# A change to a kernel

A Trainium2 kernel in raw Bass. Each change is traced through the code before it is run; then its result is given, and at the end why.

## The inputs

From the reference program:

~~~python
D_MODEL = 1024
BATCH = 1
SEQ = 256
DEPTH = 2
HEAD_DIM = 64
N_DIFF_HEADS = 4
DIFF_V_DIM = 2 * HEAD_DIM
DIFF_QK = N_DIFF_HEADS * 2 * HEAD_DIM
DIFF_WIDTH = N_DIFF_HEADS * DIFF_V_DIM
N_FOX_HEADS = 8
FOX_WIDTH = N_FOX_HEADS * HEAD_DIM
N_BUCKETS = 32
MAX_DISTANCE = 128
Q_BLOCK = 128
N_KEYS = 128
N_EXPERTS = N_KEYS * N_KEYS
PEER_HEADS = 8
PEER_TOPK = 16
PEER_QDIM = 256
PEER_HALF = PEER_QDIM // 2
TOKEN_BLOCK = 128
EPS = 1e-6
IN_SIZES = (DIFF_QK, DIFF_QK, DIFF_WIDTH, FOX_WIDTH, FOX_WIDTH, FOX_WIDTH, N_FOX_HEADS, D_MODEL, D_MODEL)
IN_WIDTH = sum(IN_SIZES)
CTX_LEN = 256
GRID_W = 64
N_MOD = 9
D_FF = 2816
FNET_GROUPS = 4
FNET_GROUP_DIM = 128
FNET_DIM = FNET_GROUPS * FNET_GROUP_DIM
NA_HEADS = 8
NA_HEAD_DIM = 64
NA_DIM = NA_HEADS * NA_HEAD_DIM
NA_KH = 8
NA_KW = 16
AB_IN_DIM = FNET_DIM + 3 * NA_DIM
AB_OUT_DIM = FNET_DIM + NA_DIM
MLA_HEADS = 8
MLA_NOPE = 128
MLA_ROPE = 64
MLA_V = 128
MLA_Q_RANK = 384
MLA_KV_RANK = 128
ROPE_BASE = 10000.0
def setup_inputs(seed=0):
    out = dict(first_inputs(seed))
    for name, value in second_inputs(seed + 1).items():
        if name != "x":
            out[name + "_2"] = value
    return out
def setup_inputs(seed=0):
    import zlib
    import numpy as np
    out = dict(_drawn_inputs(seed))
    spreads = {}
    factors = {'b_forget': 2.676,
     'diff_subln_g': 4.432,
     'norm2_g': 6.366,
     'final_norm_g': 2.815,
     'norm_g_2': 8.0,
     'ab_rpb_2': 8.0,
     'mla_g_q_2': 8.0,
     'mla_g_kv_2': 26.296,
     'final_g_2': 7.883}
    for name, (base, spread) in spreads.items():
        noise = np.random.default_rng([zlib.crc32(name.encode()), seed]).standard_normal(out[name].shape)
        drawn = base * np.exp(spread * noise) if base else spread * noise
        out[name] = __import__('jax').numpy.asarray(drawn.astype(out[name].dtype))
    for name, factor in factors.items():
        out[name] = (out[name] * factor).astype(out[name].dtype)
    return out
~~~

## The kernel

This version passes the check below. Parts that the changes do not touch are left out, as marked.

~~~python
import math
from contextlib import ExitStack
import numpy as np
import concourse.bass as bass
from concourse import mybir
F32 = mybir.dt.float32
F32R = mybir.dt.float32r
U32 = mybir.dt.uint32
ALU = mybir.AluOpType
ACT = mybir.ActivationFunctionType
AX = mybir.AxisListType.X
P = 128
D = 1024
KD = D // P
S = 256
NB = S // P
# ... lines 17 to 19 left out
NH = 8
# ... lines 21 to 45 left out
for _L in range(DEPTH):
    PLAN += [(f"{n}{_L}", f"{n}{_L}", c, False) for n, c in (
        ("vv", 8), ("dq", 4), ("dk", 4), ("fq", 4), ("fk", 4), ("gt", 16), ("mo", 8), ("ou", 8), ("wq", 16))]
# ... lines 49 to 103 left out
    for L in range(DEPTH):
        last = [-1] * (PR + 2)
# ... lines 106 to 117 left out
        return False
    if Q == QUADS - 1:
        return s % 2 == 0
    if L == 0:
        return s != 1 if Q < QUADS // 2 and Q % 2 == 0 else s % 2 == 0
    return s % 2 == 0 if Q < QUADS // 2 or Q % 2 == 0 else s == 2
def pe_sums(L, p):
    return sum(on_pe(0, i) for i in range(PAIRS * L)) + sum(on_pe(L, i) for i in range(p))
def dve_sums(L, p):
    return PAIRS * L + p - pe_sums(L, p)
def route_at(b, h):
    return PH * b + h
def scored_at(b, h):
    return 2 * b + h if h < EARLY_HEADS else 2 * h + b
def program(nc, io, place):
    with ExitStack() as ctx:
        sem = lambda name: ctx.enter_context(nc.semaphore(name))
        def sb(stack, name, shape, dt=F32):
            return stack.enter_context(nc.sbuf_tensor(name, shape, dt))
        bank = [ctx.enter_context(nc.psum_tensor(f"bank{i}", [P, 512], F32)) for i in range(8)]
        first, raw_before, split_before, order = {}, {}, {}, []
        n_raw = n_split = 0
        for name, src, n, split in PLAN:
            first[name], raw_before[name], split_before[name] = len(order), n_raw, n_split
            for t in range(n):
# ... lines 143 to 148 stand in the diff
        unit_done = sem("unit_done")
        n_sq, n_tok, n_tr, n_eva, n_evd, t_ready = (sem(n) for n in (
            "norm_squares", "norm_scaled", "norm_transposed", "norm_evac_low", "norm_evac_high", "t_ready"))
        pj_ev, v_eva, v_evd = sem("proj_evac"), sem("v_evac_act"), sem("v_evac_dve")
        ff_mm, fg_d, fg_a, cum_mm, cT_ev = (sem(n) for n in (
            "forget_mm", "forget_dve", "forget_act", "cumsum_mm", "cumsum_evac"))
        lam_d, lam_a = sem("lambda_dve"), sem("lambda_act")
        ada_full = [sem(f"ada_full{i}") for i in range(4)]
        silu_done, ada_used, mod_d = sem("cond_silu"), sem("ada_used"), sem("mods_dve")
        a_lg, a_mt, a_ex, a_rc, a_wt, a_tr, a_cp, a_pv, a_out = (sem(n) for n in (
            "att_logits", "att_max", "att_exp", "att_recip", "att_weights", "att_transposed", "att_copied",
            "att_values", "att_out"))
        ds_sq, ds_r, ds_n, ds_tr, dT_ev = (sem(n) for n in (
            "subln_squares", "subln_rstd", "subln_scaled", "subln_transposed", "subln_evac"))
        sig_done, mg_d, ou_first, xo = sem("gate_sigmoid"), sem("merge_dve"), sem("out_first_block"), sem("x_after_attention")
        c_rows = sem("forget_rows")
        vv_first, wq_half, wq_half_ev = sem("v_first_block"), sem("query_first_block"), sem("query_first_block_evac")
        wq_ev, sc_mm, sc_ev = sem("query_evac"), sem("scores_mm"), sem("scores_evac")
        rt, rt_fin, rt_exp, idx_ready = sem("route_dve"), sem("route_gates"), sem("route_exp"), sem("idx_ready")
        pair_full = [sem(f"pair_full{i}") for i in range(PR + 2)]
        dots_done, gelu_done, w_done, dg_done, vp_done, vd_done, xg = (sem(n) for n in (
            "dots_done", "gelu_done", "weights_done", "diag_done", "sums_pe", "sums_dve", "x_after_peer"))
        c_sq, c_st, c_rs, c_ap, c_hd = (sem(n) for n in (
            "ctx_squares", "ctx_stat", "ctx_rstd", "ctx_applied", "ctx_h"))
        c_sg, c_gt, c_f, c_res = (sem(n) for n in ("ctx_sigmoid", "ctx_gated", "ctx_f", "ctx_residual"))
        ab_ev, ab_v, ab_f1, ab_f1c, ab_f2, ab_y = (sem(n) for n in (
            "ab_evac", "ab_v_evac", "fft_channels", "fft_channels_evac", "fft_tokens", "fft_evac"))
        kv_ev, kv_d = sem("ctx_kv_evac"), sem("ctx_kv_normed")
        warm_src = sem("idle_matmul_source")
# ... lines 178 to 184 left out
        hT = sb(ctx, "hT", [P, KD, S])
# ... lines 186 to 194 left out
        qkT = sb(block1, "qkT", [P, 24, S])
        xc = sb(block1, "xc", [P, KD, S])
        x = sb(block1, "x", [P, NB, D])
        one = {n: sb(block1, n + "_sb", list(io[n].shape)) for n in (
            "norm1_g", "norm2_g", "final_norm_g", "subln_g", "lam", "keysT", "iota16")}
        biases = sb(block1, "biases", [P, 2 * D])
        one["relb"] = biases[:, 0:4 * S].rearrange("p (h t) -> p h t", t=S)
        one["causal"] = biases[:, 4 * S:5 * S]
        one["tri"] = biases[:, 5 * S:7 * S].rearrange("p (b t) -> p b t", t=S)
        one["w_ff"] = biases[:, 1792:1920].rearrange("p (l k h) -> p l k h", l=DEPTH, k=KD)
        fg = biases[:, 1920:1984].rearrange("p (a t) -> p a t", a=4)
        one["b_forget"] = biases[:, 1984:2000].rearrange("p (l h) -> p l h", l=DEPTH)
# ... lines 207 to 238 left out
        sc0 = qkT[:, 16:24, :].rearrange("p h (two n) -> p h two n", two=2)
# ... lines 240 to 242 left out
        cT = oneh[0:NH, :, :, :].rearrange("p a b c -> p (a b c)")[:, 0:S]
        f_c = qkT
        x_warm, tdft_tile = qkT[:, 23, :], keep["tdft"][:, 0, 0, :]
# ... lines 246 to 256 left out
        def mm_unit(pe, name, t, out, act_T):
            w = slot(pe, name, t)
            for k in range(KD):
                last = pe.matmul(out, w[:, k * P:(k + 1) * P], act_T[:, k, :], start=(k == 0), stop=(k == KD - 1))
            last.then_inc(unit_done, 1)
# ... lines 262 to 268 left out
        def att_copy(act, J, nt, tb0):
# ... lines 270 to 272 left out
            act.activation(pt[:, J % 2, 0:nt * P], bank[tb0 + J % 2][:, 0:nt * P], ACT.Copy).then_inc(a_cp, 1)
# ... lines 274 to 295 left out
                src = pr[:, J % 2, cols] if biased else bank[lb + J % 2][:, cols]
                last = act.activation(pr[:, J % 2, cols], src, ACT.Exp, bias=stat[:, J % 2, m:m + 1],
                                      scale=-1.0 if biased else 1.0, accum_out=stat[:, J % 2, 4 + m:5 + m])
            last.then_inc(a_ex, 1)
        def att_weights(dve, J, g, nk, mix=None):
            dve.wait_ge(a_ex, J + 1)
            rc = stat[:, J % 2, 8:8 + g]
            dve.reciprocal(rc, stat[:, J % 2, 4:4 + g]).then_inc(a_rc, 1)
            dve.wait_ge(a_rc, 2 * J + 1)
            p0 = pr[:, J % 2, 0:nk]
            p1 = pr[:, J % 2, nk:2 * nk] if g == 2 else None
            if mix is not None:
                dve.tensor_scalar(p1, p1, rc[:, 1:2], mix, ALU.mult, ALU.mult).then_inc(a_rc, 1)
                dve.wait_ge(a_rc, 2 * J + 2)
                dve.scalar_tensor_tensor(out=p0, in0=p0, scalar=rc[:, 0:1], in1=p1, op0=ALU.mult,
                                         op1=ALU.add).then_inc(a_wt, 1)
            elif g == 2:
                dve.tensor_scalar(p0, p0, rc[:, 0:1], None, ALU.mult).then_inc(a_rc, 1)
                dve.tensor_scalar(p1, p1, rc[:, 1:2], None, ALU.mult).then_inc(a_wt, 1)
            else:
                dve.sem_inc(a_rc, 1)
                dve.tensor_scalar(p0, p0, rc[:, 0:1], None, ALU.mult).then_inc(a_wt, 1)
        def sync(sp):
            for b in range(NB):
                sp.dma_start(x[:, b, :], io["x"][:, b, :]).then_inc(x_in[b], 16)
            for u, (row, split, value) in enumerate(order):
# ... lines 322 to 328 stand in the diff
                if u >= RING:
# ... lines 330 to 336 stand in the diff
            if i == PR:
                return att[:, :, :, :].rearrange("p a b c -> p (a b c)")
            return biases[:, :] if L else ctxKV[:, :]
        def spare_read(eng, i):
            p = last_in(0, i)
            if on_pe(0, p):
                eng.wait_ge(vp_done, pe_sums(0, p) + 1)
            else:
                eng.wait_ge(vd_done, dve_sums(0, p) + 1)
        def gpsimd(pool):
            for L in range(DEPTH):
                if L:
                    pool.wait_ge(xg, 4 * L)
                else:
                    for b in range(NB):
                        pool.wait_ge(x_in[b], 16)
                for i, (layer, t, _) in enumerate(ADA[L]):
                    u = ADA_AT[L] + i
                    if i >= 4:
                        pool.wait_ge(ada_used, ada_products(u - 3))
                    pool.dma_start(ada_w[u % 4], io["ada"][layer * NMOD * KD + t]).then_inc(ada_full[u % 4], 16)
                for p in range(PAIRS):
                    N, b = PAIRS * L + p, p // SLOTS
                    if p % TOPK == 0:
                        pool.wait_ge(idx_ready, 16 * L + p // TOPK + 1)
                    place_, _, before = PLACES[N]
                    if before < 0 and place_ >= PR - 1:
                        pool.wait_ge(unit_done, used(f"ou{L}", 7))
                    if before >= 0:
                        if on_pe(L, before):
                            pool.wait_ge(vp_done, pe_sums(L, before) + 1)
                        else:
                            pool.wait_ge(vd_done, dve_sums(L, before) + 1)
                    pool.indirect_dma_start(
                        out=pair_at(L, place_), out_offset=None, in_=io[f"expert_uv{L}"],
                        in_offset=bass.IndirectOffsetOnAxis(ap=idx[:, b, p % SLOTS:p % SLOTS + 1], axis=0)
                    ).then_inc(pair_full[place_], 16)
            late_loads(pool)
        def pair_rows(eng, L, p, v):
            place_, turn, _ = PLACES[PAIRS * L + p]
            eng.wait_ge(pair_full[place_], 16 * turn)
            return pair_at(L, place_)[:, v * D:(v + 1) * D]
        def pe_transposes(pe, z, b):
            if z % 2:
                pe.wait_ge(xo, 4 * (z // 2) + 2 * b + 2)
            else:
                pe.wait_ge(n_tok, z + b + 1)
            src = x[:, b, :] if z % 2 else n_place(z, b)
            for c in range(2):
                for k in range(4):
                    last = pe.transpose(bank[n_bank(z, b) + c][:, k * P:(k + 1) * P],
                                        src[:, (c * 4 + k) * P:(c * 4 + k + 1) * P], ident[:])
                last.then_inc(n_tr, 1)
# ... lines 390 to 403 stand in the diff
            return 2 * hp if m else 20 + hp
        def pe_filler(pe, L, f):
            name, t = (f"fq{L}", f) if f < 4 else (f"fk{L}", f - 4) if f < 8 else (f"gt{L}", f - 8)
            if f >= 2:
                pe.wait_ge(pj_ev, 32 * L + 8 + f - 1)
            if f == 3:
                pe.wait_ge(cT_ev, L + 1)
            mm_unit(pe, name, t, bank[6 + f % 2][:, 0:S], hT)
        def pe_logits1(pe, L, n):
            J = JOBS1[L] + n
            b = n // 4 % 2
            nk = (b + 1) * P
            if J >= 2:
                pe.wait_ge(a_ex, J - 1)
            if n < 8:
                hh = n % 4
                if n == 0:
                    pe.wait_ge(pj_ev, 32 * L + 8)
                    pe.wait_ge(fg_d, 6 * L + 2)
                for m in range(2):
                    last = pe.matmul(bank[J % 2][:, m * nk:(m + 1) * nk], qkT[:, 2 * hh + m, b * P:(b + 1) * P],
                                     qkT[:, 16 + hh, 0:nk], start=True, stop=True)
            else:
                hp = n % 4
                pe.wait_ge(pj_ev, 32 * L + 12 + hp + 1)
                pe.wait_ge(c_rows, 64 * (L + 1))
                for m in range(2):
                    last = pe.matmul(bank[J % 2][:, m * nk:(m + 1) * nk], qkT[:, 8 + 2 * hp + m, b * P:(b + 1) * P],
                                     qkT[:, fox_k(hp, m), 0:nk], start=True, stop=True)
# ... lines 433 to 461 left out
        def pe_scores(pe, L, h, b):
# ... lines 463 to 468 left out
            for c in range(2):
                last = pe.matmul(score_bank(b, h)[:, c * P:(c + 1) * P], qkT[:, 2 * h + c, b * P:(b + 1) * P],
                                 one["keysT"][:, L, c, :], start=True, stop=True)
            last.then_inc(sc_mm, 1)
        def pe_out(pe, L, b, ks):
            for k in ks:
# ... lines 475 to 480 left out
                if b:
                    last.then_inc(unit_done, 1)
            if b == 0:
                last.then_inc(ou_first, 1)
        def pe_query_half(pe, L, t, b):
# ... lines 486 to 496 left out
            for k in range(KD):
                last = pe.matmul(bank[4 + t % 2][:, b * P:(b + 1) * P], w[:, k * P:(k + 1) * P], hT[:, k, b * P:(b + 1) * P],
                                 start=(k == 0), stop=(k == KD - 1))
            last.then_inc(unit_done if b else wq_half, 1)
# ... lines 501 to 517 left out
        def pe_ffn_ctx(pe, F, n_in, n_out):
            for j in range(UPS):
# ... lines 520 to 524 left out
                if j < 44:
                    mm_unit(pe, f"cup{F}", j, bank[2 + 2 * (m % 3) + j % 2][:, 0:S], hT)
                yield
            res = (0, 2, 3)[F]
            for j in range(TAIL):
                if j < 22:
# ... lines 531 to 539 left out
                    last.then_inc(unit_done, 1)
# ... lines 541 to 549 left out
        def pe_ab(pe):
            u, q, y = f_c[:, 0:4, :], f_c[:, 4:12, :], f_c[:, 12:20, :]
            for j in range(AB_STEPS):
                if j < 12:
# ... lines 554 to 557 left out
                    mm_unit(pe, "cabi", j, bank[4 + j % 2][:, 0:S], hT)
# ... lines 559 to 572 left out
                if 0 <= i < 4:
# ... lines 574 to 576 left out
                    for kk in range(2):
                        for b in range(NB):
                            last = pe.matmul(bank[6 + b][:, :], hT[:, 2 * i + kk, b * P:(b + 1) * P],
                                             w[:, kk * 512:(kk + 1) * 512], start=(i == 0 and kk == 0), stop=(i == 3 and kk == 1))
                    last.then_inc(unit_done, 1)
# ... lines 582 to 605 left out
                if 0 <= st < 8:
# ... lines 607 to 610 left out
                    mm_unit(pe, "cabo", st, bank[4 + st % 2][:, 0:S], y)
# ... lines 612 to 623 left out
        def pe_ctx_kv(pe):
            pe.wait_ge(c_hd, 40)
            for t in range(2):
                mm_unit(pe, "ckv", t, bank[4 + t][:, 0:S], hT)
                yield
            pe.wait_ge(kv_ev, 3)
            pe.matmul(bank[6][:, 0:S], ones[:, 2, :], gs[:, 2, :], start=True, stop=True).then_inc(c_st, 1)
            yield
        def pe_ctx(pe, L):
            if L == 0:
                yield from pe_first_norm(pe, 0)
                yield from pe_ffn_ctx(pe, 0, 0, 1)
                yield from pe_ab(pe)
            else:
                yield from pe_first_norm(pe, 2)
                yield from pe_ffn_ctx(pe, 1, 2, 3)
                yield from pe_ffn_ctx(pe, 2, 3, 4)
                yield from pe_ctx_kv(pe)
        def pe_idle(pe, src, n):
            for _ in range(n):
                pe.matmul(bank[7][:, 0:S], src[:, 0:P], src, start=True, stop=True)
        def tensor(pe):
            pe.wait_ge(warm_src, 1)
            pe_idle(pe, x_warm, 16)
            pe.wait_ge(early_in, 48)
            for L in range(DEPTH):
                z = 2 * L
                if L == 0:
# ... lines 652 to 671 stand in the diff
                for n in range(17):
                    if n < 16:
                        if n != 8:
                            pe_logits1(pe, L, n)
                        for _ in range(1 if n < 8 or n >= 14 else 2):
                            pe_filler(pe, L, f)
                            f += 1
                        if n == 8:
                            pe_logits1(pe, L, n)
                    else:
                        pe_filler(pe, L, f)
                    if n == 2:
                        pe.wait_ge(fg_d, 6 * L + 6)
                        pe.wait_ge(pj_ev, 32 * L + 8 + f - 1)
                        for b in range(NB):
                            last = pe.matmul(bank[6 + f % 2][0:NH, S:2 * S], fg[:, 3, b * NH:(b + 1) * NH], one["tri"][:, b, :],
                                             start=(b == 0), stop=(b == NB - 1))
                        last.then_inc(cum_mm, 1)
                    if n >= 1:
                        att_weights_pe(pe, JOBS1[L] + n - 1, tiles1(n - 1), 2)
                    if n >= 2:
                        pe_values1(pe, L, n - 2)
                pe_filler(pe, L, 23)
                for b in range(NB):
                    pe.wait_ge(ds_n, 2 * L + b + 1)
                    pe.wait_ge(pj_ev, 32 * L + 31 + b)
# ... lines 698 to 703 left out
                for st in range(KD):
# ... lines 705 to 711 left out
                    last.then_inc(unit_done, 1)
# ... lines 713 to 726 left out
                for h in range(PH):
                    for t in (2 * h, 2 * h + 1):
                        if t < 2 * EARLY_HEADS:
                            pe_query_half(pe, L, t, 1)
                        else:
                            pe.wait_ge(wq_ev, 16 * L + t - 1)
                            mm_unit(pe, f"wq{L}", t, bank[4 + t % 2][:, 0:S], hT)
# ... lines 734 to 757 left out
            pe_idle(pe, tdft_tile, 4)
            pe_transposes(pe, 2 * DEPTH, 1)
            pe_idle(pe, tdft_tile, 3)
# ... lines 761 to 773 left out
        def act_norm_evac(act, z, gain, blocks=range(NB), halves=1):
            for b in blocks:
                for c in range(halves):
                    act.wait_ge(n_tr, 4 * z + 2 * b + c + 1)
                    for k in range(4 * c, 4 * c + 4):
                        last = act.activation(hT[:, k, b * P:(b + 1) * P], bank[n_bank(z, b) + c][:, k % 4 * P:(k % 4 + 1) * P],
                                              ACT.Copy, scale=gain[:, k:k + 1])
                    last.then_inc(n_evd if c else n_eva, 1)
        def act_two_heads(act, dst, bk):
            for m in range(2):
                last = act.activation(dst[:, m, :], bk, ACT.Copy, scale=half[:, m:m + 1])
            return last
        def act_filler(act, L, f):
            bk = bank[6 + f % 2][:, 0:S]
            if f < 4:
                act.wait_ge(unit_done, used(f"fq{L}", f))
                for m in range(2):
                    last = act.activation(qkT[:, 8 + 2 * f + m, :], bk, ACT.Identity, bias=half[:, 3 + m:4 + m],
                                          scale=half[:, m:m + 1])
                last.then_inc(pj_ev, 1)
            elif f < 8:
                act.wait_ge(unit_done, used(f"fk{L}", f - 4))
                for m in range(2):
                    last = act.activation(qkT[:, fox_k(f - 4, m), :], bk, ACT.Identity, bias=half[:, 7 + m:8 + m],
                                          scale=half[:, 5 + m:6 + m])
                last.then_inc(pj_ev, 1)
            else:
                act.wait_ge(unit_done, used(f"gt{L}", f - 8))
                act.activation(gateT[:, f - 8, :], bk, ACT.Copy).then_inc(pj_ev, 1)
# ... lines 803 to 807 left out
        def act_pair(act, L, p):
# ... lines 809 to 815 left out
            act.activation(wts[:, one_], gel[:, one_], ACT.Copy, scale=gates[:, b, p % SLOTS:p % SLOTS + 1]).then_inc(w_done, 1)
            if on_pe(L, p):
# ... lines 818 to 821 left out
                act.activation(dg[:, k % AHEAD, :], ident[:], ACT.Copy, scale=wts[:, one_]).then_inc(dg_done, 1)
# ... lines 823 to 835 left out
        def act_h_ctx(act, n, k):
            L, j = ((0, 0), (0, 1), (0, 2), (1, 0), (1, 1))[n]
            act.wait_ge(c_ap, 8 * n + k + 1)
            act.activation(hT[:, k, :], hT[:, k, :], ACT.Identity, bias=mods[:, L, 3 * j * KD + k, CTX:CTX + 1]
# ... lines 840 to 856 left out
        def act_ffn_ctx(act, F, n_out):
            for j in range(UPS):
                if j % 2 == 0 and j:
                    m = j // 2 - 1
                    act.wait_ge(unit_done, used(f"cup{F}", 2 * m))
# ... lines 862 to 877 left out
        def act_ab_evac(act, t, bk, u, q, kT):
            if t < 4:
                last = act.activation(u[:, t, :], bk, ACT.Copy)
            elif t < 8:
                last = act_two_heads(act, q[:, 2 * (t - 4):2 * (t - 4) + 2, :], bk)
            else:
                last = act.activation(kT[:, t - 8, :], bk, ACT.Copy)
            last.then_inc(ab_ev, 1)
        def act_fft_channels(act, s, g):
# ... lines 887 to 891 left out
            act.activation(pr[:, g % 2, :], bank[g % 2 + (0 if s else 2)][:, :], ACT.Copy).then_inc(ab_f1c, 1)
        def act_ab(act):
            u, q, y = f_c[:, 0:4, :], f_c[:, 4:12, :], f_c[:, 12:20, :]
            for j in range(AB_STEPS):
                t = j - 1
                if 0 <= t < 12:
                    act.wait_ge(unit_done, used("cabi", t))
# ... lines 899 to 904 left out
                if 0 <= g < 4:
                    act.wait_ge(ab_f2, g + 1)
                    act.activation(y[:, g, :], bank[6 + g % 2][:, 0:S], ACT.Copy).then_inc(ab_y, 1)
                if j == 16:
                    act.wait_ge(unit_done, used("cabv", 3))
                    for b in range(NB):
                        act.activation(ctxV[:, b, :], bank[6 + b][:, :], ACT.Copy).then_inc(ab_v, 1)
                for n in ab_jobs(j, 6):
                    J = JOBS_CTX + n
                    act.wait_ge(a_pv, J + 1)
                    act.activation(y[:, 4 + n % 4, n // 4 * P:(n // 4 + 1) * P], bank[4 + J % 2][:, 0:P], ACT.Copy
# ... lines 916 to 923 left out
        def act_ctx_kv(act):
            yield
            act.wait_ge(unit_done, used("ckv", 0))
            act.activation(ckr[:, 0, S:2 * S], bank[4][:, 0:S], ACT.Copy).then_inc(kv_ev, 1)
            yield
            act.wait_ge(unit_done, used("ckv", 1))
            act.activation(ckr[:, 1, S:2 * S], bank[5][:, 0:S], ACT.Copy).then_inc(kv_ev, 1)
# ... lines 931 to 946 left out
            for i in range(2):
                act.dma_start(cond[i], io["cond"][i]).then_inc(cond_in, 16)
        def act_condition(act, L):
            act.wait_ge(cond_in, 32 * (L + 1))
            for i in range(2):
                act.activation(cond[i], cond[i], ACT.Silu).then_inc(silu_done, 1)
        def scalar(act):
            for L in range(DEPTH):
                z = 2 * L
                if L == 0:
                    act.dma_start(keep["half"][:], io["half"]).then_inc(early_in, 16)
                    act.dma_start(keep["ident"][:], io["ident"]).then_inc(early_in, 16)
                    act.dma_start(one["norm1_g"][:], io["norm1_g"]).then_inc(early_in, 16)
                    act.wait_ge(early_in, 48)
                    act.activation(stat[:, 0, 12:13], half[:, 2:3], ACT.Sqrt)
                    act_norm_squares(act, z)
                    act_condition_in(act)
                else:
                    act_norm_squares(act, z, [1])
                act_norm_evac(act, z, one["norm1_g"][:, L], range(min(L, 1), NB))
                if L == 0:
                    act_condition(act, 0)
                for b in range(NB):
                    act.wait_ge(*((unit_done, used(f"vv{L}", 7)) if b else (vv_first, L + 1)))
                    act.activation(v_tok[:, b, 512:1024], bank[4 + 2 * b + 1][:, :], ACT.Copy).then_inc(v_eva, 1)
# ... lines 972 to 980 stand in the diff
                act.activation(fg[:, 2, :], fg[:, 1, :], ACT.Exp).then_inc(fg_a, 1)
                f = 0
                for n in range(17):
                    if n < 16:
                        nk = (n // 4 % 2 + 1) * P
                        if n != 8:
                            att_exp(act, JOBS1[L] + n, 2, nk, True)
                        for _ in range(1 if n < 8 or n >= 14 else 2):
                            act_filler(act, L, f)
                            f += 1
                        if n == 8:
                            att_exp(act, JOBS1[L] + n, 2, nk, True)
                        if n == 3:
                            act.wait_ge(cT_ev, L + 1)
                            act.wait_ge(pj_ev, 32 * L + 12)
                            for m in range(2):
                                act.dma_start(qkT[CROW[m]:CROW[m] + 1, 8 + m:16:2, :], cT[m:NH:2, :]).then_inc(c_rows, 16)
                        if n == 7:
                            act.wait_ge(pj_ev, 32 * L + 16)
                            for m in range(2):
                                act.dma_start(qkT[CROW[m] + 1:CROW[m] + 2, fox_k(0, m):fox_k(0, m) + (7 if m else 4):1 + m, :],
                                              cT[m:NH:2, :]).then_inc(c_rows, 16)
                    else:
                        act_filler(act, L, f)
                    if n == 0:
                        act.wait_ge(fg_d, 6 * L + 5)
                        act.activation(fg[:, 1, :], fg[:, 2, :], ACT.Ln).then_inc(fg_a, 1)
                    if n == 2:
                        act.wait_ge(cum_mm, L + 1)
                        act.activation(cT[:, :], bank[6 + f % 2][0:NH, S:2 * S], ACT.Copy).then_inc(cT_ev, 1)
# ... lines 1011 to 1016 left out
                for b in range(NB):
                    act.wait_ge(ds_tr, 2 * L + b + 1)
                    act.activation(dT[:, :, b * P:(b + 1) * P], bank[6 + b][:, :].rearrange("p (h t) -> p h t", h=ND),
                                   ACT.Copy, scale=lamb[:, 6:7]).then_inc(dT_ev, 1)
                act.wait_ge(pj_ev, 32 * L + 32)
# ... lines 1022 to 1025 left out
                act.wait_ge(unit_done, used(f"mo{L}", 7))
                act.dma_start(g2row, io["norm2_rows"][L]).then_inc(row_in, 16)
                act.activation(stat[:, 0, 12:13], half[:, 2:3], ACT.Sqrt)
                act_norm_evac(act, z + 1, one["norm2_g"][:, L], [0])
                act_norm_squares(act, z + 1, [0])
                for t in range(2 * EARLY_HEADS):
# ... lines 1032 to 1035 left out
                    act.activation(qkT[:, t, 0:P], bank[4 + t % 2][:, 0:P], ACT.Copy).then_inc(wq_half_ev, 1)
                    if t == 2:
                        act_norm_evac(act, z + 1, one["norm2_g"][:, L], [1])
                    if t % 2:
                        act_scores(act, L, t // 2, 0)
                for h in range(PH):
                    for t in (2 * h, 2 * h + 1):
                        act.wait_ge(unit_done, used(f"wq{L}", t))
                        cols = slice(P if t < 2 * EARLY_HEADS else 0, S)
                        act.activation(qkT[:, t, cols], bank[4 + t % 2][:, cols], ACT.Copy).then_inc(wq_ev, 1)
# ... lines 1046 to 1080 left out
            act_norm_evac(act, 2 * DEPTH, one["final_norm_g"][:, :], [1])
            act_second(act)
        def act_scores(act, L, h, b):
# ... lines 1084 to 1088 left out
            act.activation((sc0, sc1)[b][:, h, :, :], score_bank(b, h)[:, 0:S].rearrange("p (c n) -> p c n", c=2), ACT.Copy,
# ... lines 1090 to 1096 left out
        def next_gain(L):
            return one["norm1_g"][:, L + 1] if L + 1 < DEPTH else one["final_norm_g"][:, :]
        def dve_norm_evac(dve, z, gain, blocks=range(NB)):
            for b in blocks:
                dve.wait_ge(n_tr, 4 * z + 2 * b + 2)
                dve.tensor_tensor(hT[:, 4:8, b * P:(b + 1) * P], bank[n_bank(z, b) + 1][:, :].rearrange("p (k t) -> p k t", k=4),
# ... lines 1103 to 1203 left out
        def dve_route_third(dve, L, b, h):
# ... lines 1205 to 1212 left out
            dve.tensor_tensor(oneh[:], bf2[:].unsqueeze(3).to_broadcast(full),
                              one["iota16"][:, :].unsqueeze(1).unsqueeze(1).to_broadcast(full), ALU.is_equal).then_inc(rt, 1)
# ... lines 1215 to 1281 left out
        def dve_apply_ctx(dve, n, ks):
            L, j = ((0, 0), (0, 1), (0, 2), (1, 0), (1, 1))[n]
            for k in ks:
                dve.scalar_tensor_tensor(out=hT[:, k, :], in0=xc[:, k, :], scalar=gA[:, L, j, k, CTX:CTX + 1], in1=rs[:, 0, :],
# ... lines 1286 to 1290 left out
        def dve_residual_ctx(dve, R, m):
            L, j, name, t = ((0, 0, "cdn0", last_unit(m)), (0, 1, "cabo", m), (0, 2, "cdn1", last_unit(m)),
                             (1, 0, "cdn2", last_unit(m)))[R]
            dve.wait_ge(unit_done, used(name, t))
# ... lines 1295 to 1306 left out
        def dve_ffn_ctx(dve, F, n_out):
            R = (0, 2, 3)[F]
            for j in range(UPS + TAIL):
                if j % 2 == 0 and 4 <= j <= 46:
# ... lines 1311 to 1314 left out
                    dve.wait_ge(unit_done, used(f"cup{F}", 2 * m + 1))
# ... lines 1316 to 1349 left out
            else:
                yield from dve_first_norm(dve, 2)
                yield from dve_ffn_ctx(dve, 1, 3)
                yield from dve_ffn_ctx(dve, 2, 4)
                yield from dve_ctx_kv(dve)
        def vector(dve):
            dve.memset(x_warm, 0.0).then_inc(warm_src, 1)
            for L in range(DEPTH):
                z = 2 * L
                dve_at[0] = 0
                dve_norm_scale(dve, z, range(min(L, 1), NB))
                if L == 0:
                    dve.wait_ge(early_in, 48)
                dve_norm_evac(dve, z, one["norm1_g"][:, L], range(min(L, 1), NB))
                dve.wait_ge(silu_done, 2 * (L + 1))
                for b in range(NB):
                    dve_ada(dve, L, 5 + 2 * L)
                    dve.wait_ge(*((unit_done, used(f"vv{L}", 7)) if b else (vv_first, L + 1)))
                    dve.tensor_copy(v_tok[:, b, 0:512], bank[4 + 2 * b][:, :]).then_inc(v_evd, 1)
                dve_ada(dve, L, 5)
                dve.wait_ge(const_in, CONSTS)
                lm = one["lam"]
                for i in range(2):
                    dve.tensor_tensor(lprod[:, i, :], lm[:, L, 2 * i, :], lm[:, L, 2 * i + 1, :], ALU.mult).then_inc(lam_d, 1)
                dve.wait_ge(lam_d, 6 * L + 2)
                dve.tensor_reduce(lamb[:, 0:2], lprod, AX, ALU.add).then_inc(lam_d, 1)
# ... lines 1376 to 1382 stand in the diff
                dve.wait_ge(fg_d, 6 * L + 3)
                dve.tensor_tensor(az, az, z_, ALU.min).then_inc(fg_d, 1)
                dve.wait_ge(lam_a, L + 1)
                dve.tensor_tensor(lamb[:, 4:5], lamb[:, 3:4], lamb[:, 2:3], ALU.subtract).then_inc(lam_d, 1)
                dve.wait_ge(lam_d, 6 * L + 4)
                dve.tensor_scalar(lamb[:, 5:6], lamb[:, 4:5], -lam_init(L), None, ALU.add).then_inc(lam_d, 1)
                dve.tensor_scalar(lamb[:, 6:7], one["subln_g"][:, L:L + 1], 1.0 - lam_init(L), None, ALU.mult).then_inc(lam_d, 1)
                dve.wait_ge(lam_d, 6 * L + 6)
                for n in range(18):
                    if n < 16:
                        nk = (n // 4 % 2 + 1) * P
                        if n < 8:
                            att_biased_max(dve, JOBS1[L] + n, 2, nk, one["relb"][:, n % 4, S - nk:S])
                        else:
                            att_biased_max(dve, JOBS1[L] + n, 2, nk, one["causal"][:, S - nk:S])
                        if n == 0:
                            dve.wait_ge(fg_a, 2 * L + 1)
                            dve.tensor_scalar(ez, ez, 1.0, None, ALU.add).then_inc(fg_d, 1)
                        if n == 1:
                            dve.wait_ge(fg_a, 2 * L + 2)
                            dve.scalar_tensor_tensor(out=ls, in0=z_, scalar=0.0, in1=az, op0=ALU.min,
                                                     op1=ALU.subtract).then_inc(fg_d, 1)
                        dve_ada(dve, L, 1)
                        att_weights(dve, JOBS1[L] + n, 2, nk, lamb[:, 5:6] if n < 8 else None)
                    if n >= 2:
                        dve_out1(dve, L, n - 2)
# ... lines 1409 to 1414 left out
                for st in range(KD):
                    bk, other = bank[st % 4], pt[:, st % 2, 0:S]
                    dve.wait_ge(unit_done, used(f"mo{L}", st))
# ... lines 1418 to 1426 left out
                for b in range(NB):
                    if b:
                        dve.wait_ge(unit_done, used(f"ou{L}", 7))
# ... lines 1430 to 1434 left out
                    dve_norm_evac(dve, z + 1, one["norm2_g"][:, L], [b])
# ... lines 1436 to 1461 left out
            dve_norm_evac(dve, 2 * DEPTH, one["final_norm_g"][:, :], [1])
# ... lines 1463 to 1484 left out
        def store(sp):
            for i in (0, 2):
                sp.wait_ge(l_a, i + 1)
                sp.dma_start(io["out"][:, 2 * i:2 * i + 2, :], h2[:, 2 * i:2 * i + 2, :]).then_inc(stored, 16)
            sp.wait_ge(stored, 16 * 4)
# ... lines 1490 to 1507 left out
        def act_lat_square(act, n, k):
# ... lines 1509 to 1512 left out
            act.activation(sqb[:, k % 4, :], hT[:, k, :], ACT.Square).then_inc(l_sq, 1)
        def act_lat_high(act, n, k):
            L, j = NORMS[n]
            if k == 0:
                act.wait_ge(mod_d, 4 if n >= 4 else 3 if n >= 1 else 2)
                act.activation(high[n][:, :, S:SX], mods[:, L, 3 * j * KD:(3 * j + 1) * KD, LAT:LAT + 1].to_broadcast([P, KD, 2]),
                               ACT.Copy).then_inc(l_sh, 1)
            if n:
                act.wait_ge(l_res, 8 * (n - 1) + k + 1)
            act.activation(high[n][:, k, 0:S], hT[:, k, :], ACT.Copy, scale=gA[:, L, j, k, LAT:LAT + 1]).then_inc(l_h, 1)
        def dve_lat_low(dve, n, k):
# ... lines 1524 to 1532 left out
            dve.scalar_tensor_tensor(out=low[n][:, k, 0:S], in0=hT[:, k, :], scalar=gA[:, L, j, k, LAT:LAT + 1],
# ... lines 1534 to 1543 left out
        def dve_residual(dve, R, m):
# ... lines 1545 to 1550 left out
            dve.scalar_tensor_tensor(out=hT[:, m, :], in0=src[:, 0:S],
                                     scalar=mods[:, L, (3 * j + 2) * KD + m, LAT:LAT + 1], in1=hT[:, m, :], op0=ALU.mult,
                                     op1=ALU.add).then_inc(l_res, 1)
        def act_high(act, s):
# ... lines 1555 to 1558 left out
            act.activation(wr[:, s % SPLIT, :], ring[:, u % RING, :], ACT.Copy).then_inc(w_high, 1)
# ... lines 1560 to 1614 left out
        def act_ffn(act, F):
            n, s0 = FFN_NORM[F], S0[F]
            def f_high(m):
                act.wait_ge(l_f, KF * F + m + 1)
                act.activation(fr[:, m, :], ft[:, m % 2, :], ACT.Copy).then_inc(l_fr, 1)
# ... lines 1620 to 1633 left out
            for d in range(23):
                if d == 2:
                    act.activation(stat[:, 0, 12:13], half[:, 2:3], ACT.Sqrt)
                for m in range(KD):
                    if last_unit(m) + 1 == d:
# ... lines 1639 to 1641 left out
                        if F == 3:
                            act.activation(h2[:, m, :], hT[:, m, :], ACT.Copy, scale=late["final_g"][:, m:m + 1]).then_inc(l_fin, 1)
# ... lines 1644 to 1773 left out
        def act_lat_ab(act):
            act_lat_root(act, 1)
            for t in range(16):
# ... lines 1777 to 1779 left out
                if 4 <= t < 8:
# ... lines 1781 to 1783 left out
                    last = act_two_heads(act, lab_q[:, 2 * (t - 4):2 * (t - 4) + 2, :], whole)
# ... lines 1785 to 1788 left out
            for b in range(NB):
                act.wait_ge(ab_vt, b + 1)
                act.activation(lab_v[:, b, :], bank[4 + b][:, :], ACT.Copy).then_inc(ab_v, 1)
            for n in range(18):
# ... lines 1793 to 1796 left out
                if n >= 3 and n % 2:
# ... lines 1798 to 1800 left out
                    act.activation(hr1[:, i % 4, toks], bank[4 + i % 2][:, 0:P], ACT.Copy).then_inc(a_or, 1)
            for g in range(6):
                if g < 4:
                    act_fft_channels(act, 1, g)
                if g >= 2:
                    act.wait_ge(ab_f2, 4 + g - 1)
                    act.activation(yr[:, g - 2, 0:S], bank[6 + g % 2][:, 0:S], ACT.Copy).then_inc(ab_y, 1)
# ... lines 1808 to 1868 left out
        def pe_mla(pe):
# ... lines 1870 to 1893 left out
            for h in range(NH):
# ... lines 1895 to 1897 left out
                last.then_inc(unit_done if h == NH - 1 else m_mm, 1)
# ... lines 1899 to 1906 left out
            for n in range(16 + 3):
                if n < 16:
                    J, hh, b = JOBS_MLA + n, n // 2, n % 2
                    pe.wait_ge(a_ex, J - 1)
                    pe.wait_ge(m_kv, NH)
# ... lines 1912 to 1915 left out
                    if b == 0 and hh + 2 < NH:
# ... lines 1917 to 1922 left out
                if 0 <= n - 2 < 16:
                    J = JOBS_MLA + n - 2
                    if n == 2:
                        pe.wait_ge(m_kv, NH + 1)
# ... lines 1927 to 1934 left out
                if n >= 4 and n % 2 == 0:
# ... lines 1936 to 1941 left out
                    last.then_inc(unit_done if h == NH - 1 else m_mm, 1)
# ... lines 1943 to 1951 left out
        def act_mla(act):
            act_lat_root(act, 4)
            for t in range(5):
# ... lines 1955 to 1965 left out
                if t < 3:
                    act.wait_ge(m_ev, t + 1)
                    act.activation(cqr[:, t, :], cq[:, t, :], ACT.Copy, scale=late["mla_gq"][:, t:t + 1]).then_inc(m_cr, 1)
# ... lines 1969 to 1973 left out
            for h in range(NH):
                act.wait_ge(*((unit_done, used("mkv", 0)) if h == NH - 1 else (m_mm, h + 1)))
                act.activation(qa[:, h, :], bank[h % 4][:, 0:S], ACT.Copy).then_inc(m_kv, 1)
            act.wait_ge(m_mm, NH)
            act.activation(ctok[:, :, :].rearrange("p a r -> p (a r)"), bank[5][:, :], ACT.Copy).then_inc(m_kv, 1)
            for n in range(20):
# ... lines 1980 to 1983 left out
                if 2 <= n < 18:
                    J, hh, b = JOBS_MLA + n - 2, (n - 2) // 2, n % 2
                    act.wait_ge(a_pv, J + 1)
                    if hh >= 2:
                        act.wait_ge(m_mm, NH + hh - 1)
                    act.activation(ov[:, hh % 2, b * P:(b + 1) * P], bank[4 + J % 2][:, 0:P], ACT.Copy).then_inc(a_out, 1)
                if n >= 5 and n % 2:
                    h = (n - 5) // 2
                    act.wait_ge(*((unit_done, used("mkv", 1)) if h == NH - 1 else (m_mm, NH + h + 1)))
                    act.activation(hr1[:, h, 0:S], bank[7][:, 0:S], ACT.Copy).then_inc(a_or, 1)
# ... lines 1994 to 2007 left out
        def dve_mla(dve):
# ... lines 2009 to 2048 left out
            for n in range(20):
                if n < 16:
                    att_plain_max(dve, JOBS_MLA + n, 1, 2 * S)
                    if n % 2 == 0 and n // 2 + 2 < NH:
# ... lines 2053 to 2079 left out
        def act_second(act):
            act.wait_ge(n_evd, 10)
            act.wait_ge(n_eva, 10)
            act.activation(rsx[:, S:SX], keep["cdft"][:, 0:1].to_broadcast([P, 2]), ACT.Copy)
# ... lines 2084 to 2114 left out
        lat_cond_in, lat_ada_used = sem("lat_cond_in"), sem("lat_ada_used")
        lat_ada_full = [sem(f"lat_ada_full{i}") for i in range(3)]
        mod_step = sem("mods_step")
        n_root, n_rstd, ds_root, c_root, l_root, m_root = (sem(n) for n in (
            "norm_root", "norm_rstd", "subln_root", "ctx_root", "lat_root", "mla_root"))
        sp_used, w_high, w_low = sem("split_unit_done"), sem("weights_high"), sem("weights_low")
        l_sq, l_st, l_rs, l_a, l_h, l_l, l_res = (sem(n) for n in (
            "lat_squares", "lat_stat", "lat_rstd", "lat_out", "lat_high", "lat_low", "lat_residual"))
        l_sh, l_shl, l_tg, l_tu, ab_t, ab_qt, ab_vt, m_t = (sem(n) for n in (
            "shift_high", "shift_low", "lat_gate_scaled", "lat_up_scaled", "ab_scaled", "ab_q_shifted", "ab_v_transposed",
            "mla_scaled"))
        l_si, l_f, l_fr, l_fl = (sem(n) for n in ("lat_silu", "lat_f", "lat_f_high", "lat_f_low"))
        m_ev, m_st, m_rs, m_ap, m_q, m_rot, m_r1, m_rp, m_mm, m_kv = (sem(n) for n in (
            "mla_evac", "mla_stat", "mla_rstd", "mla_applied", "mla_q", "mla_rotated", "mla_rope_parts",
            "mla_roped", "mla_kv_mm", "mla_kv"))
        stored, l_fin = sem("stored"), sem("lat_weighted")
        m_lo = sem("mla_out_low")
        a_or, ab_yl, m_cr, m_cl = (sem(n) for n in ("att_out_high", "fft_low", "mla_cq_high", "mla_cq_low"))
# ... lines 2133 to 2157 left out
        with ExitStack() as for_mla:
            qT = sb(for_mla, "qT", [P, 8, 2 * S])
            qa = sb(for_mla, "qa", [P, NH, S])
# ... lines 2161 to 2172 left out
        def _(sp):
            sync(sp)
            store(sp)
# ... lines 2176 to 2197 left out
def _layout(v):
    f = np.float32
    parts = {}
    for L in range(DEPTH):
        w = v["w_in"][L]
        dq, dk, dv, fq, fk, fv = (w[:, i * 512:(i + 1) * 512] for i in range(6))
        for name, a in (("dq", dq), ("dk", dk), ("fq", fq), ("fk", fk), ("gt", w[:, 3080:]), ("wq", v["w_query"][L])):
# ... lines 2205 to 2223 left out
    uk = v["mla_w_uk_2"][0].reshape(P, NH, P).transpose(2, 1, 0).reshape(P, NH * P)
# ... lines 2225 to 2231 left out
    io = {"stream": np.concatenate(list(parts.values()), 0)}
# ... lines 2233 to 2246 left out
        io[n] = _cols(v[n])
# ... lines 2248 to 2250 left out
    io["b_forget"] = np.repeat(v["b_forget"][None], P, 0)
    tri = (np.arange(S)[:, None] <= np.arange(S)[None]).astype(f)
    io["tri"] = tri.reshape(NB, P, S).transpose(1, 0, 2)
    io["w_ff"] = v["w_in"][:, :, 3072:3080].reshape(DEPTH, KD, P, NH).transpose(2, 0, 1, 3)
    io["keysT"] = v["sub_keys"].transpose(3, 0, 1, 2)
    io["iota16"] = np.repeat(np.arange(TOPK, dtype=f)[None], P, 0)
    for L in range(DEPTH):
# ... lines 2258 to 2270 left out
    rp = np.where(inside[None, None, :, None, :], rp, f(NEG)).reshape(NH, NB, P, S)
    rp = rp.transpose(2, 1, 0, 3).reshape(P, NB * NH, S)
# ... lines 2273 to 2296 left out
def kernel(**inputs):
# ... lines 2298 to 2301 left out
    io = {n: nc.dram_tensor("in_" + n, a.shape, F32, kind="ExternalInput").ap() for n, a in arrays.items()}
    io["out"] = nc.dram_tensor("out_0", (P, KD, S), F32, kind="ExternalOutput").ap()
# ... lines 2304 to 2307 left out
~~~

## The check

Each version is built for the chip and then run in the instruction-level simulator with its race detector on. The run must end, and the outputs must be finite and agree with the reference within bounds. A version can fail by a data race, a semaphore race, a deadlock, NaN or inf, wrong values, a read of memory that it has not written, or a refusal by the build. The simulator fills memory that was never written with NaN and refuses most reads of bytes that still belong to an earlier tile.

## Change 1, to the kernel above

~~~diff
--- before.py
+++ after.py
@@ -143,6 +143,7 @@
                 n_raw, n_split = n_raw + (not split), n_split + split
                 order.append((place[src] + t, split, n_split if split else n_raw))
         x_in = [sem(f"x_in{b}") for b in range(NB)]
+        forget_in = sem("forget_weights_in")
         early_in, const_in, row_in, cond_in, late_in, bias_in = (
             sem(n) for n in ("early_in", "const_in", "norm2_row_in", "cond_in", "late_in", "bias_in"))
         slot_full = [sem(f"slot_full{i}") for i in range(RING)]
@@ -322,7 +323,7 @@
                 if u == RING:
                     for name in ("relb", "lam", "w_ff", "b_forget", "tri", "causal", "subln_g", "norm2_g",
                                  "final_norm_g", "keysT", "iota16"):
-                        sp.dma_start(one[name][:], io[name]).then_inc(const_in, 16)
+                        sp.dma_start(one[name][:], io[name]).then_inc(forget_in if name == "w_ff" else const_in, 16)
                     for name in ("ada_b", "norm_g", "ones", "cdft", "tdft", "mla_gkv"):
                         sp.dma_start(keep[name][:], io[name]).then_inc(const_in, 16)
                     sp.dma_start(xc[:], io["ctxT"]).then_inc(const_in, 16)
@@ -330,7 +331,7 @@
                     _, old_split, old_value = order[u - RING]
                     sp.wait_ge(w_low if old_split else unit_done, old_value)
                 sp.dma_start(ring[:, u % RING, :], io["stream"][row]).then_inc(slot_full[u % RING], 16)
-        CONSTS = 16 * 18
+        CONSTS = 16 * 17
         def pair_at(L, i):
             if i < PR:
                 return gring[:, i, :]
@@ -390,14 +391,23 @@
         def pe_normed(pe, z, b):
             pe.wait_ge(n_eva, 2 * z + b + 1)
             pe.wait_ge(n_evd, 2 * z + b + 1)
+        def pe_forget(pe, L, b, k):
+            if k == 0:
+                pe.wait_ge(forget_in, 16)
+            last = pe.matmul(bank[b][:, S:S + NH], hT[:, k, b * P:(b + 1) * P], one["w_ff"][:, L, k, :],
+                             start=(k == 0), stop=(k == KD - 1))
+            if b == 0 and k == KD - 1:
+                last.then_inc(ff_mm, 1)
         def pe_v(pe, L, b, ks):
             for k in ks:
                 w = slot(pe, f"vv{L}", k)
                 for c in range(2):
                     last = pe.matmul(bank[4 + 2 * b + c][:, :], hT[:, k, b * P:(b + 1) * P], w[:, c * 512:(c + 1) * 512],
                                      start=(k == 0), stop=(k == KD - 1))
-                if b:
-                    last.then_inc(unit_done, 1)
+                    if b and c:
+                        last.then_inc(unit_done, 1)
+                    if b:
+                        pe_forget(pe, L, 1 - c, k)
             if b == 0 and KD - 1 in ks:
                 last.then_inc(vv_first, 1)
         def fox_k(hp, m):
@@ -652,20 +662,18 @@
                     pe_transposes(pe, 0, 0)
                     pe_normed(pe, 0, 0)
                 pe_v(pe, L, 0, range(V_EARLY if L else 0, KD))
+                if L:
+                    pe_idle(pe, tdft_tile, 4)
                 pe_transposes(pe, z, 1)
+                if L:
+                    pe_idle(pe, tdft_tile, 3)
                 pe_normed(pe, z, 1)
                 pe_v(pe, L, 1, range(KD))
                 for t in range(8):
-                    if t >= 4:
-                        pe.wait_ge(pj_ev, 32 * L + t - 3)
-                    mm_unit(pe, f"dq{L}" if t < 4 else f"dk{L}", t % 4, bank[t % 4][:, 0:S], hT)
+                    if t >= 2:
+                        pe.wait_ge(pj_ev, 32 * L + t - 1)
+                    mm_unit(pe, f"dq{L}" if t < 4 else f"dk{L}", t % 4, bank[2 + t % 2][:, 0:S], hT)
                 pe.wait_ge(const_in, CONSTS)
-                pe.wait_ge(pj_ev, 32 * L + 7)
-                for b in range(NB):
-                    for k in range(KD):
-                        last = pe.matmul(bank[b][:, 0:NH], hT[:, k, b * P:(b + 1) * P], one["w_ff"][:, L, k, :],
-                                         start=(k == 0), stop=(k == KD - 1))
-                last.then_inc(ff_mm, 1)
                 pe.wait_ge(v_eva, 2 * L + 2)
                 pe.wait_ge(v_evd, 2 * L + 2)
                 f = 0
@@ -972,9 +980,9 @@
                 for t in range(8):
                     act.wait_ge(unit_done, used(f"dq{L}", t) if t < 4 else used(f"dk{L}", t - 4))
                     if t < 4:
-                        act_two_heads(act, qkT[:, 2 * t:2 * t + 2, :], bank[t][:, 0:S]).then_inc(pj_ev, 1)
+                        act_two_heads(act, qkT[:, 2 * t:2 * t + 2, :], bank[2 + t % 2][:, 0:S]).then_inc(pj_ev, 1)
                     else:
-                        act.activation(qkT[:, 16 + t - 4, :], bank[t - 4][:, 0:S], ACT.Copy).then_inc(pj_ev, 1)
+                        act.activation(qkT[:, 16 + t - 4, :], bank[2 + t % 2][:, 0:S], ACT.Copy).then_inc(pj_ev, 1)
                 act.wait_ge(lam_d, 6 * L + 3)
                 act.activation(lamb[:, 2:4], lamb[:, 0:2], ACT.Exp).then_inc(lam_a, 1)
                 act.wait_ge(fg_d, 6 * L + 4)
@@ -1376,7 +1384,7 @@
                 dve.wait_ge(ff_mm, L + 1)
                 z_, az, ez, ls = (fg[:, i, :] for i in range(4))
                 for b in range(NB):
-                    dve.tensor_tensor(z_[:, b * NH:(b + 1) * NH], bank[b][:, 0:NH], one["b_forget"][:, L, :],
+                    dve.tensor_tensor(z_[:, b * NH:(b + 1) * NH], bank[b][:, S:S + NH], one["b_forget"][:, L, :],
                                       ALU.add).then_inc(fg_d, 1)
                 dve.wait_ge(fg_d, 6 * L + 2)
                 dve.tensor_scalar(az, z_, -1.0, None, ALU.mult).then_inc(fg_d, 1)
~~~

### Trace

1. The diff, hunk by hunk.
 - New semaphore `forget_in`.
 - The `w_ff` load increments `forget_in` instead of `const_in`.
 - `CONSTS` goes from 16*18 to 16*17.
 - New `pe_forget` writes `bank[b][:, S:S + NH]` (columns 256 to 263) from `hT` and `w_ff`, and increments `ff_mm`. `pe_v` calls it when b is 1, and its `unit_done` increment moves inside the c loop.
 - In layer 1, `pe_idle` runs 4 and 3 matmuls into bank 7 around the block 1 transposes. The dq/dk units move from banks 0 to 3 to banks 2 and 3, with waits from t=2. The old forget block goes, with its wait `pj_ev, 32 * L + 7`.
 - ACT's dq/dk evacuation reads `bank[2 + t % 2]`.
 - DVE's forget add reads columns S to S+NH of banks 0 and 1.

2. Constant counts. The first list has 11 names, and one now goes elsewhere, leaving 10. The second list has 6, and `xc` makes 1. 10 + 6 + 1 = 17, so `CONSTS` is 272 and matches the remaining increments. `forget_in` receives one DMA, hence 16, and the wait is 16. The Trainium skill's DMA page says only the full 16 means that all the data has landed, and no other DMA shares this semaphore. DVE still takes `b_forget` under `const_in, CONSTS`. The printed reader of `w_ff` is PE alone, and it waits on `forget_in` at k=0 before its first matmul on it.

3. Can the earlier wait on `forget_in` hang? PE now needs `w_ff` during V block 1, before any dq unit. SP issues it at `if u == RING`, and that branch stands ahead of `if u >= RING: ... wait_ge(...)`. The iterations u < RING skip the printed unit-release wait, so the load is issued without PE progress. Layer 1 finds the semaphore already at 16. This closes.

4. Trips of `pe_v` with b=1.
 - k=0, c=0: matmul into bank 6, no increment, then `pe_forget(L, 1, 0)`, which starts bank 1.
 - k=0, c=1: matmul into bank 7, `unit_done` +1, then `pe_forget(L, 0, 0)`, which starts bank 0.
 - k=4: the same four matmuls with start=False.
 - k=7: bank 6, bank 1 with stop, bank 7 with `unit_done`, bank 0 with stop and `ff_mm` +1.
 `unit_done` rises 8 times, as before, each time on the last reader of that ring slot, because the forget matmuls read no ring slot. ACT and DVE read banks 6 and 7 after `used("vv", 7)`, which is the k=7, c=1 matmul. Bank 6's last matmul is earlier still, and matmuls complete in program order.
 `ff_mm` rises once per layer, on the last forget matmul, so `ff_mm >= L + 1` covers both banks. For b=0 neither new branch runs, and `last` is still the c=1 matmul that carries `vv_first`.

5. Do the interleaved groups clear each other's bits? The Trainium skill's PSUM page says a first matmul clears written-bits over its whole 2 KiB bank in the quadrants written. The four groups live in four separate banks, 6, 1, 7 and 0. No other group opens in banks 0 or 1 until the logits. Each first matmul starts and the seven after it add. Eight fp32 columns at 256 fit inside 512. This closes.

6. Are banks 0 and 1 free when V block 1 begins? `pe_normed(pe, z, 1)` waits for `n_eva` and `n_evd` at 2z+2, and these count in order, so all norm transposes up to there have been evacuated, whatever `n_bank` returns. At layer 1 block 1's transposes need `n_tok`, set after x of the previous layer is scaled, which comes after its PEER sums are read. The old dq units entered banks 0 and 1 a few instructions later behind the same waits. `hT` is read for both blocks, and both are normalised by then.

7. Bank reuse by dq/dk. t=0 writes bank 2 and t=1 bank 3. t=2 waits `pj_ev >= 32L+1`, which is ACT's evacuation of t=0 from bank 2. t=4 waits 32L+3, covering t=2. t=7 waits 32L+6, covering t=5 in bank 3. The wait value t-1 is exactly the count after unit t-2. ACT reads `bank[2 + t % 2]` in both branches, matching the writer for every t. Per layer `pj_ev` rises by 8 and then 24, so the base 32L holds.
 Could ACT be waiting on PE? Before t=0 ACT copies V block 1, needing `used("vv", 7)`, which PE passed before dq. No cycle follows.

8. DVE reads banks 0 and 1 while PE runs dq/dk. PE is then in banks 2 and 3, so there is no bank conflict. The next printed write of bank 0 or 1 is `pe_logits1`, whose n=0 waits `pj_ev, 32 * L + 8` and `fg_d, 6 * L + 2`. The two bias adds are the first two `fg_d` increments of the layer, so both reads are done. n=1 follows in PE order.
 The removed wait for 32L+7 guarded old bank contents; the wait for 32L+8 at n=0 is stronger and comes before any later use of banks 2 and 3. Fillers enter banks 6 and 7 behind `v_eva` and `v_evd`, which remain.

9. The idle matmuls at layer 1. They write `bank[7][:, 0:S]` from `tdft_tile`, loaded under `const_in` and waited for by PE in layer 0. V block 1 starts bank 7 afresh afterwards at k=0, so the idle sums are discarded. V block 0 is complete in banks 4 and 5. Two questions remain.
 - Does something still read bank 7 when the first four run? The context work of layer 0 ends with `cabo` in banks 4 and 5, which needs `y[:, 0:4]` already evacuated from banks 6 and 7. The PEER sum bank is in left-out lines.
 - Is `n_bank(2, 1) + 1` bank 7, so that the last three overwrite transposes still being read? `n_bank` is left out.
 The tail of the program has the same sequence, 4 idles, `pe_transposes(pe, 2 * DEPTH, 1)`, 3 idles, for another even z after another PEER layer. That supports neither being bank 7, though it does not prove it for z=2.

10. Reuse of the `biases` buffer. Layer 1 gathers into it after `unit_done` for `ou1` 7, a PE point past the last `w_ff` read. The `w_ff` DMA is ordered before it through PE's `forget_in` wait. One more semaphore among about 140 printed ones, plus the ring and pair sets, should fit the 256 on the core, of which some are reserved; the full total cannot be formed.

11. Weighing. Counts, bank reuse and increments agree. The riskiest printed access is the forget group in banks 0 and 1 against DVE's later read and the logits; `pe.wait_ge(fg_d, 6 * L + 2)` closes it. The remaining doubt is the idle matmuls in bank 7 against the unseen `n_bank` and sum banks. The forecast is a pass.

Verdict before the run: it passes the check (chance of passing: 86 in 100).

### Result

The version passed the check.

## Why change 1 passed

A near version failed with a data race:

~~~text
PsumBankConflict: PSUM bank conflict (core 0): DVE READ(bank0) and the earlier PE WRITE(bank0) both use PSUM bank 0, partitions 0-31, and nothing orders them: the earlier instruction is PE instruction #120 and engine DVE is only synchronized with PE instructions through #80.
Prior Instruction I-1579 :  PE Matmult out=[dt.float32@bank0_set:[[512, 128], [1, 256]]] in=[dt.float32@hT_set+1792:[[2048, 128], [1, 256]], dt.float32@ring_set+3968:[[9216, 128], [1, 128]]] start_tensor_calc=False stop_tensor_calc=True tile_size=(128, 128) tile_position=(0, 0)  update:S[unit_done]++1
[cut]
~~~

From that version to this one:

~~~diff
--- before.py
+++ after.py
@@ -671,7 +671,7 @@
                 pe_v(pe, L, 1, range(KD))
                 for t in range(8):
-                    if t >= 4:
-                        pe.wait_ge(pj_ev, 32 * L + t - 3)
-                    mm_unit(pe, f"dq{L}" if t < 4 else f"dk{L}", t % 4, bank[t % 4][:, 0:S], hT)
+                    if t >= 2:
+                        pe.wait_ge(pj_ev, 32 * L + t - 1)
+                    mm_unit(pe, f"dq{L}" if t < 4 else f"dk{L}", t % 4, bank[2 + t % 2][:, 0:S], hT)
                 pe.wait_ge(const_in, CONSTS)
                 pe.wait_ge(v_eva, 2 * L + 2)
@@ -981,7 +981,7 @@
                     act.wait_ge(unit_done, used(f"dq{L}", t) if t < 4 else used(f"dk{L}", t - 4))
                     if t < 4:
-                        act_two_heads(act, qkT[:, 2 * t:2 * t + 2, :], bank[t][:, 0:S]).then_inc(pj_ev, 1)
+                        act_two_heads(act, qkT[:, 2 * t:2 * t + 2, :], bank[2 + t % 2][:, 0:S]).then_inc(pj_ev, 1)
                     else:
-                        act.activation(qkT[:, 16 + t - 4, :], bank[t - 4][:, 0:S], ACT.Copy).then_inc(pj_ev, 1)
+                        act.activation(qkT[:, 16 + t - 4, :], bank[2 + t % 2][:, 0:S], ACT.Copy).then_inc(pj_ev, 1)
                 act.wait_ge(lam_d, 6 * L + 3)
                 act.activation(lamb[:, 2:4], lamb[:, 0:2], ACT.Exp).then_inc(lam_a, 1)
~~~

The weakest place is the stretch between `ff_mm` and DVE's forget add. The forget sums now finish inside `pe_v`, so `ff_mm` rises before the dq and dk units. DVE waits only for `ff_mm, L + 1` there and then reads `bank[b][:, S:S + NH]` in banks 0 and 1. PE needs nothing from DVE's add before it issues dq and dk.

Safety therefore rests on those units staying out of the two banks: `bank[2 + t % 2][:, 0:S]`, with `pj_ev, 32 * L + t - 1` from t=2 and the same bank expression in ACT's evacuation. The first later printed write to banks 0 or 1 is `pe_logits1`, where n=0 waits `fg_d, 6 * L + 2`, that is, both adds.

The near version kept `bank[t % 4]`. The earlier access in its message is a 256-column matmul into bank 0, from the ring and `hT`, that ends a group and increments `unit_done`: a t=0 or t=4 unit. The DVE read is not printed, but the counts place it: in layer 0 the printed code issues 16 idle matmuls, 8 transposes, 16 V matmuls, 8 transposes and then 32 V and forget matmuls, so #80 is the matmul that increments `ff_mm`, and #120, five units of eight later, ends the t=4 unit. A DVE synchronized only through #80 that reads bank 0 is at the forget add. The columns are disjoint (0 to 255 against 256 to 263), but the message faults the shared bank. The PSUM page likewise says that different addresses in one bank and quadrant collide.

The trace in hindsight. The forecast was right. Step 8 decided it, with step 7: dq and dk run in banks 2 and 3 while DVE reads banks 0 and 1, and the logits wait for both adds.

Step 9 rested on left-out lines: `n_bank`, the PEER sum banks and the waits before `cabo`. It inferred from the program's tail that bank 7 is free. In step 6 the claim that x is scaled after its PEER sums are read is unseen too, and step 10 could not form the semaphore total. The pass settles these doubts for the simulator only; a run on a chip is not run.

To carry over. When a matmul result is finished earlier but read by another engine at the same place as before, list every PE write to that PSUM bank between the new signal and the read: disjoint columns do not separate them, so each write needs another bank or quadrant, or must be ordered with the read, for example by a wait on the reader.
